# A change to a kernel

A Trainium2 kernel in raw Bass. Each change is traced through the code before it is run; then its result is given, and at the end why.

## The inputs

From the reference program:

~~~python
D_MODEL = 2048
BATCH = 1
SEQ = 512
DEPTH = 1
DEC_BATCH = 8
DEC_SEQ = 1
PAST_LEN = 512
PAGE_SIZE = 128
ATTN_HEADS = 8
ATTN_HEAD_DIM = 128
IDX_HEADS = 16
IDX_HEAD_DIM = 64
TOPK_MAX = 256
Q_BLOCK = 128
RET_HEADS = 8
RET_DK = 128
RET_DV = 128
RET_CHUNK = 128
ROPE_BASE = 10000.0
D_FF = 4 * D_MODEL
EPS = 1e-6
MIX_WIDTH = ATTN_HEADS * ATTN_HEAD_DIM + RET_HEADS * RET_DV
PROJ_SPLITS = (ATTN_HEADS * ATTN_HEAD_DIM, ATTN_HEAD_DIM, ATTN_HEAD_DIM,
               IDX_HEADS * IDX_HEAD_DIM, IDX_HEAD_DIM, IDX_HEADS,
               RET_HEADS * RET_DK, RET_HEADS * RET_DK, RET_HEADS * RET_DV, RET_HEADS * RET_DV)
PROJ_WIDTH = sum(PROJ_SPLITS)
kernel_name = 'dsa_retention_parallel_hybrid_step'
_drawn_inputs = setup_inputs
def setup_inputs(seed: int = 0) -> dict:
    key = jax.random.key(seed)
    ks = jax.random.split(key, 17)
    n_pages = PAST_LEN // PAGE_SIZE
    used = DEC_BATCH * n_pages
    n_pool = used + max(1, used // 4)
    f32 = jnp.float32
    gamma = 1.0 - jnp.exp2(-5.0 - jnp.arange(RET_HEADS, dtype=f32))
    ret_std = jnp.sqrt(1.0 / (1.0 - gamma ** 2)) * (RET_DK ** -0.5)
    page_table = jax.random.permutation(ks[6], n_pool)[:used].reshape(DEC_BATCH, n_pages).astype(jnp.int32)
    return {
        'x_prompt': jax.random.normal(ks[0], (BATCH, SEQ, D_MODEL), f32),
        'x_sample': jax.random.normal(ks[1], (DEC_BATCH, DEC_SEQ, D_MODEL), f32),
        'cache_k': jax.random.normal(ks[2], (n_pool, PAGE_SIZE, ATTN_HEAD_DIM), f32),
        'cache_v': jax.random.normal(ks[3], (n_pool, PAGE_SIZE, ATTN_HEAD_DIM), f32),
        'cache_idx_k': jax.random.normal(ks[4], (n_pool, PAGE_SIZE, IDX_HEAD_DIM), f32),
        'state_ret': jax.random.normal(ks[5], (DEC_BATCH, RET_HEADS, RET_DK, RET_DV), f32) * ret_std[None, :, None, None],
        'page_table': page_table,
        'norm1_g': 1.0 + 0.02 * jax.random.normal(ks[7], (D_MODEL,), f32),
        'w_in': jax.random.normal(ks[8], (D_MODEL, PROJ_WIDTH), f32) * (D_MODEL ** -0.5),
        'idx_k_norm_g': 1.0 + 0.02 * jax.random.normal(ks[9], (IDX_HEAD_DIM,), f32),
        'idx_k_norm_b': 0.02 * jax.random.normal(ks[10], (IDX_HEAD_DIM,), f32),
        'w_out': jax.random.normal(ks[11], (MIX_WIDTH, D_MODEL), f32) * (MIX_WIDTH ** -0.5),
        'norm2_g': 1.0 + 0.02 * jax.random.normal(ks[12], (D_MODEL,), f32),
        'w_up': jax.random.normal(ks[13], (D_MODEL, D_FF), f32) * (D_MODEL ** -0.5),
        'w_down': jax.random.normal(ks[14], (D_FF, D_MODEL), f32) * (D_FF ** -0.5),
        'final_norm_g': 1.0 + 0.02 * jax.random.normal(ks[15], (D_MODEL,), f32),
    }
def setup_inputs(seed=0):
    import zlib
    import numpy as np
    out = dict(_drawn_inputs(seed))
    spreads = {}
    factors = {'norm2_g': 3.364, 'final_norm_g': 2.733}
    for name, (base, spread) in spreads.items():
        noise = np.random.default_rng([zlib.crc32(name.encode()), seed]).standard_normal(out[name].shape)
        drawn = base * np.exp(spread * noise) if base else spread * noise
        out[name] = __import__('jax').numpy.asarray(drawn.astype(out[name].dtype))
    for name, factor in factors.items():
        out[name] = (out[name] * factor).astype(out[name].dtype)
    return out
~~~

## The kernel

This version passes the check below. Parts that the changes do not touch are left out, as marked.

~~~python
from contextlib import ExitStack, contextmanager
import concourse.bass as bass
from concourse import mybir
P = 128
D = 2048
KT = D // P
NP_, NS = 512, 8
T = NP_ + NS
HT = T // 2
QB = NP_ // P
NH = 8
IH, ID = 16, 64
TOPK = 128
PAGES = 4
CL = PAGES * P
CW = CL + 2
# ... lines 17 to 19 left out
EPS = 1e-6
MASKED = -1e30
TAKEN = -3.0e38
OFF_QA, OFF_KA, OFF_VA, OFF_QI = 0, 1024, 1152, 1280
# ... lines 24 to 30 stand in the diff
PIECES = [(0, 1, 0, 0), (1, 1, 2, 1), (0, 2, 0, 1), (0, 3, 1, 0), (1, 2, 3, 0), (0, 4, 1, 1), (0, 5, 2, 0), (1, 3, 3, 1)]
ACT_PIECES = 3
F32, F32R, BF16, I32 = mybir.dt.float32, mybir.dt.float32r, mybir.dt.bfloat16, mybir.dt.int32
ALU = mybir.AluOpType
ACT = mybir.ActivationFunctionType
X = mybir.AxisListType.X
def unit_of(tile):
    return 2 * tile
class Chain:
    def __init__(self, eng, sem):
        self.eng, self.sem, self.n, self.at = eng, sem, 0, 0
# ... lines 42 to 47 left out
        at, n = self.at, self.n
# ... lines 49 to 52 left out
        self.at, self.n = at, n + count * per
def build(nc, x_prompt, x_sample, cache_k, cache_v, cache_idx_k, state_ret, page_table, norm1_g, w_in,
# ... lines 55 to 57 left out
    with ctx:
        BASE = 16512
        def at(name, offset, shape, dt=F32):
            return nc.alloc_sbuf_tensor_at(name, shape, dt, offset=BASE + offset)
        def sem(name):
            return ctx.enter_context(nc.semaphore(name))
# ... lines 64 to 69 left out
        mix = at("mix", M0, [P, KT, T])
# ... lines 71 to 74 left out
        vpages = at("vpages", M0 + 16640, [P, NS * PAGES, P])
        R0 = 140800
        xr = at("xr", R0, [P, KT, T])
        qi = at("qi", R0, [P, 8, T])
        qa = at("qa", R0 + 16640, [P, NH, T])
        ipages = at("ipages", R0 + 16640, [P, NS * PAGES, ID])
        relu_p = at("relu_p", R0 + 16640 + 8192, [P, 2, NP_])
        ki_dup = at("ki_dup", R0 + 16640 + 12288, [P, 5, 2 * ID])
        kt_b = at("kt_b", R0, [P, 2, CW])
        am_s = at("am_s", R0 + 4128, [64, CW])
        p_s = at("p_s", R0 + 6208, [64, CW])
# ... lines 86 to 91 stand in the diff
        rg = at("rg", R0 + 6240, [P, T])
        dh = at("dh", R0 + 8320, [P, NP_])
        ro = at("ro", R0 + 10368, [P, T])
        rs = at("rs", R0 + 12448, [P, NS, P])
        o = 174080
        small = {}
        for name, shape, dt, nbytes in (
                ("const", [P, 368], F32, 1472), ("ones", [P, P], F32, 512), ("gcol", [P, 48], F32, 192),
# ... lines 100 to 109 stand in the diff
        graw = at("graw", H0 + 8192, [48, P])
        lng = at("lng", H0 + 8704, [P, 2, ID])
# ... lines 112 to 118 stand in the diff
        sq5 = at("sq5", H0 + 16256, [P, 5, ID])
# ... lines 120 to 129 stand in the diff
        vbd = at("vbd", H0 + 5120, [NS, NS, P])
        ktok = at("ktok", H0 + 10240, [P, QB, P])
        rst = at("rst", H0 + 10240, [P, P])
        ks_tok = at("ks_tok", H0 + 12288, [NS, P])
# ... lines 134 to 146 left out
        ident, cmask = const[:, 0:P], const[:, P:2 * P]
        zeta, gamma = const[:, 256:288].rearrange("p (k h) -> p k h", h=NH), const[:, 288:296]
        expand, fold = const[0:NS, 296:360], const[0:64, 360:368]
        g1, g2, gf = gcol[:, 0:16], gcol[:, 16:32], gcol[:, 32:48]
        G = ctx.enter_context(nc.psum_tensor("product", [P, 4, 512], F32))
        B = ctx.enter_context(nc.psum_tensor("banks", [P, 4, 512], F32))
        def pair(p, rows=P):
            return G[0:rows, 2 * p:2 * p + 2, 0:HT]
        def halves(x):
            return x.rearrange("p (a b) -> p a b", a=2)
# ... lines 157 to 165 left out
        s_evac = sem("tile_taken")
# ... lines 167 to 198 left out
        def _(sp):
            def load_unit(slot, n, src, cols=P):
                if not isinstance(n, int) or n >= 2:
                    sp.wait_ge(s_lo, n - 1)
                sp.dma_start(w_raw[:, slot, :, 0:cols], src.rearrange("(k p) c -> p k c", p=P)).then_inc(s_raw[slot], 16)
            def rows(w, half, col, cols=P):
                return w[half * 1024:half * 1024 + 1024, bass.ds(col, cols)]
            sp.dma_start(pt_i[:, :], page_table.rearrange("b j -> (b j)")[None, :]).then_inc(s_pt, 16)
            for tb in range(QB):
                sp.dma_start(x_in[:, tb, :], x_prompt[0, tb * P:(tb + 1) * P, :]).then_inc(s_x[tb], 16)
            sp.dma_start(xs_in[:, :], x_sample.rearrange("b o d -> (b o) d")).then_inc(s_x[4], 16)
            load_unit(0, 0, rows(w_in, 0, OFF_KA))
# ... lines 211 to 220 stand in the diff
                for u in range(4):
                    load_unit(u % 2, unit_of(TILE_QI) + 4 * i + u, rows(w_in, u % 2, OFF_QI + 256 * i + P * (u // 2)))
                    for v in range(2):
                        j = 8 * i + 2 * u + v
                        page = sp.value_load(pt_i[0:1, one(j)])
                        for dst, cache, s in ((ipages, cache_idx_k, s_pi), (kpages, cache_k, s_pk),
                                              (vpages, cache_v, s_pv)):
                            sp.dma_start(dst[:, one(j), :], cache[one(page), :, :].rearrange("a p d -> p a d")
                                         ).then_inc(s, 16)
# ... lines 230 to 235 stand in the diff
                    load_unit(u % 2, unit_of(TILE_HEAD) + 8 * i + u, rows(w_in, u % 2, off + P * i))
                    if u == 4:
                        sp.wait_ge(s_head, i + 1)
                        sp.dma_start(dh[:, :], decay[one(i), :, :].rearrange("a p n -> (a p) n")).then_inc(s_dh, 16)
                        sp.wait_ge(s_rso, 16 * i + 16)
# ... lines 241 to 254 left out
            sp.wait_ge(s_kvo, 64)
            sp.wait_ge(s_rst, 16 * NH + 16)
            sp.wait_ge(s_rso, 16 * NH + 16)
            for n, (s, count, tb, half) in enumerate(PIECES):
                sp.wait_ge(s_fin[s], count)
                cols = slice(half * D // 2, (half + 1) * D // 2)
                sp.dma_start(y_p[0, tb * P:(tb + 1) * P, cols], out_t[:, tb, cols]).then_inc(s_out, 16)
            sp.wait_ge(s_fin[1], ACT_PIECES + 1)
            sp.dma_start(y_s.rearrange("b o d -> (b o) d"), out_s[:, :]).then_inc(s_out, 16)
            sp.wait_ge(s_out, 16 * (2 * QB + 1))
        @block.gpsimd
        def _(pool):
            def low(n, slot, raw, cols=P):
                pool.wait_ge(s_hi, n + 1)
                pool.wait_ge(s_raw[raw], 16 * (n // 2 + 1) if isinstance(n, int) else 0)
# ... lines 270 to 276 stand in the diff
                        slot, raw = (first + u) % RING, u % 2
                        pool.wait_ge(s_hi, first + 4 * i + u + 1)
                        pool.wait_ge(s_raw[raw], 16 * (2 * i + (first + u) // 2 + 1))
                        nc.gpsimd.tensor_tensor(w_lo[:, slot, :, :], w_raw[:, raw, :, :],
# ... lines 281 to 288 left out
        def _(pe):
            def unit(n, slot, hi, lo, out, first, last, k0=0, cols=P, ready=None, ready_at=0):
                pe.wait_ge(s_lo, n + 1)
                for k in range(8):
                    if ready is not None:
                        if ready is s_t1:
                            pe.wait_ge(*((s_t1p, k0 + k + 1) if k0 + k < NH else (s_t1, k0 + k + 1 - NH)))
# ... lines 296 to 303 left out
            def tile(m, m_static, n, base_unit, cols=P, ready=None, between=None):
                out = pair(m_static % 2)[0:cols]
                if m_static >= 2:
                    pe.wait_ge(s_evac, m - 1)
                a = unit(n, base_unit % RING, a_hi, a_lo, out, True, False, 0, cols, ready)
                a.then_inc(s_used, 1)
                if between:
                    between()
                b = unit(n + 1, (base_unit + 1) % RING, a_hi, a_lo, out, False, True, 8, cols, ready)
                b.then_inc(s_used, 1)
            def turn(out, x, n):
                return nc.tensor.transpose(out, x, ident[0:n, 0:n])
            def mm(out, lhsT, rhs, start=True, stop=True):
                return nc.tensor.matmul(out, lhsT, rhs, start=start, stop=stop, skip_group_check=True)
            pe.wait_ge(s_cst, 16)
            pe.wait_ge(s_gr, 48)
            turn(B[:, 3, 0:48], graw[:, :], 48).then_inc(s_gt, 1)
            for tb in range(5):
                pe.wait_ge(s_x[tb], 16)
            for f in range(KT):
# ... lines 324 to 330 left out
                turn(B[:, b + 1, 0:NS], xs_in[:, f * P:(f + 1) * P], NS).then_inc(s_xt, 1)
            tile(0, 0, 0, 0, ready=s_a0)
            pe.wait_ge(s_xr, KT)
            pe.wait_ge(s_diag, 1)
# ... lines 335 to 404 stand in the diff
                        pe.wait_ge(s_ak, step - 1)
                    for g in range(PAGES):
                        last = turn(B[:, step % 2, g * P:(g + 1) * P], kpages[:, PAGES * step + g, :], P)
# ... lines 408 to 437 stand in the diff
                def head_tile(u, between=None):
                    tile(m0 + u, TILE_HEAD + u, n0 + 2 * u, unit_of(TILE_HEAD) + 2 * u, between=between)
                def fill(e):
                    pe.wait_ge(s_xd, e0 + TAKEN0 + max(e - 3, 0))
# ... lines 442 to 447 stand in the diff
                    last.then_inc(s_xp, 1)
                    turn(B[0:NS, fill(1), 0:P], rv[:, NP_:T], P).then_inc(s_xp, 1)
                    pe.wait_ge(s_qc, i + 1)
# ... lines 451 to 453 left out
                def output_and_decay():
# ... lines 455 to 468 left out
                    turn(B[0:NS, fill(16), 0:P], rk[:, NP_:T], P).then_inc(s_xp, 1)
# ... lines 470 to 481 left out
                for j in range(2):
                    x = fill(17 + j)
                    pe.wait_ge(s_xd, e0 + TAKEN0 + 17)
                    mm(B[:, x, :], ks_tok[:, :], vbd[:, 4 * j:4 * j + 4, :]).then_inc(s_xp, 1)
# ... lines 486 to 499 left out
                for n, cols in enumerate((slice(0, NP_), slice(NP_, T))):
                    pe.wait_ge(s_sq, 2 * i + 1 + n)
                    mm(B[:, fill(22 + n), 0:cols.stop - cols.start], ones[:, :], rv[:, cols]).then_inc(s_xp, 1)
# ... lines 503 to 506 left out
            pe.wait_ge(s_n2, KT + 1)
# ... lines 508 to 514 left out
            def down(m0, n0, ready_at, t, u):
                pe.wait_ge(s_evac, m0 + CH + t - 1)
                unit(n0 + 16 + t, (unit_of(TILE_MLP) + u) % RING, b_hi, b_lo, pair((TILE_MLP + u) % 2), True, True,
                     ready=s_b, ready_at=ready_at).then_inc(s_used, 1)
            def turn_rows(f):
# ... lines 520 to 525 left out
                turn(B[0:NS, b + 1, 0:P], yt[:, f % 2, NP_:T], P).then_inc(s_yx, 1)
# ... lines 527 to 546 left out
        def _(act):
            def high(n, slot, raw, cols=P, first=False):
                act.wait_ge(s_raw[raw], 16 * (n // 2 + 1) if isinstance(n, int) else n)
                if not first:
                    act.wait_ge(s_used, n - 3)
                nc.scalar.copy(w_hi[:, slot, :, 0:cols], w_raw[:, raw, :, 0:cols]).then_inc(s_hi, 1)
            def high_at(base, four_i, u):
                act.wait_ge(s_raw[u % 2], 8 * four_i + 16 * ((base + u) // 2 + 1))
                act.wait_ge(s_used, four_i + base + u - 3)
                nc.scalar.copy(w_hi[:, (base + u) % RING, :, :], w_raw[:, u % 2, :, :]).then_inc(s_hi, 1)
            def act_fn(out, in_, fn, **kw):
                return nc.scalar.activation(out, in_, fn, **kw)
# ... lines 559 to 562 left out
            for n, g in enumerate((idx_k_norm_g, idx_k_norm_b)):
                act.dma_start(lng[:, n, :], g[None, :].to_broadcast([P, ID])).then_inc(s_lng, 16)
            act.wait_ge(s_set, 1)
            for tb in range(5):
                act.wait_ge(s_x[tb], 16)
                if tb:
                    act.wait_ge(s_ssq, tb)
# ... lines 570 to 576 left out
            for f in range(KT):
                if f == 8:
                    high(0, 0, 0, first=True)
                    high(1, 1, 1, first=True)
                b = 2 * (f % 2)
# ... lines 582 to 601 stand in the diff
            act.dma_start(ik_p[0].rearrange("(k p) d -> p k d", p=P), ki_dup[:, 0:QB, 0:ID]).then_inc(s_rst, 16)
            act.dma_start(ik_s.rearrange("b o d -> (b o) d"), ki_dup[0:NS, 4, 0:ID]).then_inc(s_rso, 16)
            with act.Fori(0, 4) as i:
# ... lines 605 to 607 left out
            for b in range(1, QB):
                for h in range(IH):
                    act.wait_ge(s_is, j + 1)
                    if j >= 2:
# ... lines 612 to 626 stand in the diff
                    act.wait_ge(s_aq, b - 1)
                nc.scalar.copy(kt_b[:, b % 2, 0:CL], B[:, b % 2, :])
                nc.scalar.copy(kt_b[:, b % 2, CL:CL + 1], kt[:, NP_ + b:NP_ + b + 1]).then_inc(s_ak, 1)
# ... lines 630 to 636 stand in the diff
                    act.wait_ge(s_used, 2 * m + 2)
                    p = m_pair
                    nc.scalar.copy(t2[0:64, :].rearrange("p (a b) -> p a b", a=2), G[64:128, 2 * p:2 * p + 2, 0:HT])
                    nc.scalar.copy(t2[64:128, :].rearrange("p (a b) -> p a b", a=2), G[0:64, 2 * p:2 * p + 2, 0:HT]
# ... lines 641 to 643 left out
                for b in range(QB):
                    act.wait_ge(s_nm, 4 * i + b + 1)
                    n = slice(QOFF[b], QOFF[b] + P * (b + 1))
                    act_fn(p_h[:, n], p_h[:, n], ACT.Exp, bias=st[:, 25 + b:26 + b],
                           accum_out=st[:, 29 + b:30 + b]).then_inc(s_exp, 1)
# ... lines 649 to 659 left out
                act.wait_ge(s_evac, TILE_HEAD + 4 * i + 4)
                act_fn(t2[:, :], rg[:, :], ACT.Tanh, scale=0.5).then_inc(s_th, 1)
                act.wait_ge(s_xd, 24 * i + TAKEN0 + 20)
                act_fn(rv[:, 0:NP_], ro[:, 0:NP_], ACT.Square).then_inc(s_sq, 1)
                act.wait_ge(s_xd, 24 * i + TAKEN0 + 22)
                act_fn(rv[:, NP_:T], ro[:, NP_:T], ACT.Square).then_inc(s_sq, 1)
# ... lines 666 to 668 left out
                act_fn(rk[:, :], rv[:, :], ACT.Sqrt).then_inc(s_hs, 1)
            act.wait_ge(s_used, unit_of(TILE_OUT))
            for k in range(KT):
                if k == KT - 1:
                    act.wait_ge(s_head, NH + 1)
                nc.scalar.copy(a_hi[:, k, :], mix[:, k, :]).then_inc(s_t1h, 1)
# ... lines 675 to 678 left out
            act.wait_ge(s_evac, TILE_MLP)
            for k in range(KT):
                act_fn(a_hi[:, k, :], xr[:, k, :], ACT.Identity, scale=g2[:, k:k + 1]).then_inc(s_t2h, 1)
            act.wait_ge(s_n2v, 1)
            act_fn(ny[:, :], nv[:, :], ACT.Sqrt).then_inc(s_n2s, 1)
            first, last_down = unit_of(TILE_MLP) + 4, UNITS - KT
# ... lines 685 to 696 left out
            for f in range(KT - 5, KT):
                if f == KT - 1:
                    act.wait_ge(s_nfv, 1)
                    act_fn(st[:, 75:80], st[:, 70:75], ACT.Sqrt).then_inc(s_nfs, 1)
                rows_of(f)
            act.wait_ge(s_rn, 1)
            act.wait_ge(s_ye, KT)
            for s, _, tb, half in PIECES:
                if s == 1:
                    x = out_t[:, tb, half * D // 2:(half + 1) * D // 2]
                    act_fn(x, x, ACT.Identity, scale=st[:, 75 + tb:76 + tb]).then_inc(s_fin[1], 1)
            act_fn(out_s[:, :], out_s[:, :], ACT.Identity, scale=st[0:NS, 79:80]).then_inc(s_fin[1], 1)
        @block.vector
        def _(dve):
# ... lines 711 to 719 left out
            v.memset(st[:, :], 1.0).then_inc(s_set, 1)
# ... lines 721 to 723 left out
            for f in range(KT):
                dve.wait_ge(s_xr, f + 1)
                step(v.tensor_scalar(a_hi[:, f, :], xr[:, f, :], g1[:, f:f + 1], None, ALU.mult))
                v.scalar_tensor_tensor(out=a_lo[:, f, :], in0=xr[:, f, :], scalar=g1[:, f:f + 1],
                                       in1=a_hi[:, f, :].bitcast(F32), op0=ALU.mult, op1=ALU.subtract).then_inc(s_a0, 1)
            dve.wait_ge(s_ssq, 5)
            v.tensor_scalar(st[:, 5:10], st[:, 0:5], 1.0 / D, EPS, ALU.mult, ALU.add).then_inc(s_var, 1)
# ... lines 731 to 738 left out
            v.tensor_copy(rb[:, NP_:T], B[:, 1, 0:NS]).then_inc(s_rbd, 1)
            dve.wait_ge(s_rbd, 1)
            dve.wait_ge(s_rot, 16)
            for n in range(2):
                step(v.tensor_tensor(cs[:, n, :], cs[:, n, :], rb[:, :], ALU.mult))
            def scaled(out, m, p, rows_=P):
# ... lines 745 to 767 stand in the diff
                return x.unsqueeze(2).to_broadcast([P, 5, ID])
# ... lines 769 to 780 stand in the diff
            step(v.tensor_tensor(sq5[:, :, :], xc[:, :, :], xc[:, :, :], ALU.mult))
            step(v.tensor_reduce(var, sq5[:, :, :], X, ALU.add))
            step(v.tensor_scalar(var, var, 1.0 / ID, EPS, ALU.mult, ALU.add))
# ... lines 784 to 787 left out
            step(v.tensor_tensor(xc[:, :, :], xc[:, :, :], spread(y5), ALU.mult))
            step(v.tensor_tensor(xc[:, :, :], xc[:, :, :], per_column(lng[:, 0, :]), ALU.mult))
            dve.wait_ge(s_spill, 16)
# ... lines 791 to 812 stand in the diff
                for h in range(IH):
                    dve.wait_ge(s_rl, j + 1)
                    if h == 0:
                        ins = v.tensor_scalar(score[:, b - 1, 0:n], relu_p[:, j % 2, 0:n], wi[:, b, h:h + 1], None,
# ... lines 817 to 825 left out
                diag = score[:, b - 1, b * P:(b + 1) * P]
                step(v.tensor_tensor(diag, diag, cmask, ALU.add))
            for b in range(NS):
# ... lines 829 to 840 stand in the diff
                def take(scores, n_rows):
                    for _ in range(TOPK // 8 // 4):
                        m8 = st[0:n_rows, 48:56]
                        step(v.max(m8, scores))
                        v.tensor_copy(st[:, 65:66], st[:, 64:65])
# ... lines 846 to 864 stand in the diff
            v.tensor_reduce(st[0:64, 42:43], p_s[:, :], X, ALU.max, negate=True).then_inc(s_nms, 1)
            dve.wait_ge(s_exps, 1)
            step(v.reciprocal(st[0:64, 44:45], st[0:64, 43:44]))
            v.tensor_scalar(p_s[:, :], p_s[:, :], st[0:64, 44:45], None, ALU.mult).then_inc(s_ps, 1)
            dve.wait_ge(s_ps, 1)
            v.tensor_scalar(diag_s[:, :], ident[0:64, 0:64], p_s[:, CL:CL + 1], None, ALU.mult).then_inc(s_dg, 1)
            dve.wait_ge(s_apt, 1)
# ... lines 872 to 879 stand in the diff
                    dve.wait_ge(s_xp, e0 + e + 1)
                    return e % 4
                def rotate(out, m, p, s_out, nth, c):
                    dve.wait_ge(s_used, 2 * m + 2)
                    dve.wait_ge(s_swap, 2 * i + nth)
                    v.scalar_tensor_tensor(out=halves(out), in0=pair(p), scalar=c, in1=halves(cs[:, 0, :]),
                                           op0=ALU.mult, op1=ALU.mult)
                    v.scalar_tensor_tensor(out=t2[:, :], in0=t2[:, :], scalar=c, in1=cs[:, 1, :],
                                           op0=ALU.mult, op1=ALU.mult).then_inc(s_evac, 1)
                    dve.wait_ge(s_evac, m + 1)
                    v.tensor_tensor(out, out, t2[:, :], ALU.add).then_inc(s_out, 1)
# ... lines 891 to 896 left out
                for b in range(QB):
                    n = slice(QOFF[b], QOFF[b] + P * (b + 1))
                    x = full(2 + b)
                    v.scalar_tensor_tensor(out=p_h[:, n], in0=B[:, x, 0:P * (b + 1)], scalar=scale,
                                           in1=cmask if b == 0 else am[:, b - 1, 0:P * (b + 1)],
                                           op0=ALU.mult, op1=ALU.add).then_inc(s_xd, 1)
                    dve.wait_ge(s_xd, e0 + TAKEN0 + b + 3)
                    v.tensor_reduce(st[:, 25 + b:26 + b], p_h[:, n], X, ALU.max, negate=True).then_inc(s_nm, 1)
# ... lines 905 to 915 left out
                v.tensor_copy(row(mix, i)[:, 0:NP_], B[:, full(10), :]).then_inc(s_xd, 1)
# ... lines 917 to 922 left out
                v.tensor_tensor(ktok[:, :, :], B[:, full(15), :].rearrange("p (k d) -> p k d", d=P),
                                st[:, 37:41].unsqueeze(2).to_broadcast([P, QB, P]), ALU.mult).then_inc(s_xd, 1)
                v.tensor_copy(ks_tok[:, :], B[0:NS, full(16), 0:P]).then_inc(s_xd, 1)
                v.tensor_tensor(vbd[:, :, :], vs_tok[:, :].unsqueeze(1).to_broadcast([NS, NS, P]),
                                ident[0:NS, 0:NS].unsqueeze(2).to_broadcast([NS, NS, P]), ALU.mult).then_inc(s_vbd, 1)
                scaled(halves(rg[:, :]), m0 + 3, (TILE_HEAD + 1) % 2)
                dve.wait_ge(s_rs, 16 * i + 16)
                for j in range(2):
                    r4 = rs[:, 4 * j:4 * j + 4, :]
                    v.scalar_tensor_tensor(out=r4, in0=r4, scalar=st[:, 41:42],
                                           in1=B[:, full(17 + j), :].rearrange("p (b e) -> p b e", e=P),
                                           op0=ALU.mult, op1=ALU.add).then_inc(s_xd, 1)
# ... lines 935 to 937 left out
                for n, cols in enumerate((slice(0, NP_), slice(NP_, T))):
                    v.tensor_scalar(rv[:, cols], B[:, full(22 + n), 0:cols.stop - cols.start], 1.0 / P, EPS,
                                    ALU.mult, ALU.add).then_inc(s_xd, 1)
# ... lines 941 to 946 left out
                v.scalar_tensor_tensor(out=row(mix, i + NH), in0=rk[:, :], scalar=0.5, in1=rg[:, :],
                                       op0=ALU.mult, op1=ALU.mult).then_inc(s_head, 1)
# ... lines 949 to 1072 left out
~~~

## The check

Each version is built for the chip and then run in the instruction-level simulator with its race detector on. The run must end, and the outputs must be finite and agree with the reference within bounds. A version can fail by a data race, a semaphore race, a deadlock, NaN or inf, wrong values, a read of memory that it has not written, or a refusal by the build. The simulator fills memory that was never written with NaN and refuses most reads of bytes that still belong to an earlier tile.

## Change 1, to the kernel above

~~~diff
--- before.py
+++ after.py
@@ -24,7 +24,7 @@
 OFF_KI, OFF_QR, OFF_KR, OFF_VR, OFF_GR = 2304, 2384, 3408, 4432, 5456
 KIWI = ID + IH
 RING = 4
-TILE_QI, TILE_QA, TILE_HEAD, TILE_OUT, TILE_MLP = 3, 11, 19, 51, 67
+TILE_QI, TILE_QA, TILE_VA, TILE_HEAD, TILE_OUT, TILE_MLP = 2, 10, 18, 19, 51, 67
 TAKEN0 = 2
 UNITS = 2 * TILE_MLP + NCHUNK * (2 * CH + KT)
 LAST_TILE, LAST_UNIT = TILE_MLP + 24 * (NCHUNK - 1), UNITS - 2 * CH - KT
@@ -86,6 +86,8 @@
         pt_s = at("pt_s", R0 + 8288, [P, PAGES, 64])
         diag_s = at("diag_s", R0 + 9312, [64, 64])
         pown_s = at("pown_s", R0 + 9568, [NS, 64])
+        vt = at("vt", R0 + 9856, [P, T])
+        relu_s = at("relu_s", R0, [P, 2, 257])
         rq = at("rq", R0, [P, T])
         rk = at("rk", R0 + 2080, [P, T])
         rv = at("rv", R0 + 4160, [P, T])
@@ -100,10 +102,13 @@
                 ("rb", [P, T], F32, 2080), ("kt", [P, T], F32, 2080), ("vtok", [P, QB, P], F32, 2048),
                 ("vs", [NS, P], F32, 512), ("kit", [P, T], F32, 2080), ("wi", [P, 5, IH], F32, 320),
                 ("am", [P, QB - 1, NP_], BF16, 3072), ("st", [P, 96], F32, 384), ("pt_i", [1, 32], I32, 128)):
+            if name == "am":
+                AM_OFFSET = o - 174080
             small[name] = at(name, o, shape, dt)
             o += nbytes
         const, ones, gcol, rb, kt, vtok, vs, kit, wi, am, st, pt_i = small.values()
         assert o <= 188960
+        kit_o = at("kit_o", 174080 + AM_OFFSET, [P, NP_])
         cs = at("cs", 188960, [P, 2, T])
         H0 = 193120
         xs_in = at("xs_in", H0, [NS, D])
@@ -112,7 +117,7 @@
         rdiag = at("rdiag", H0 + 11296, [P, 5, P])
         kout = at("kout", H0, [P, QB, P])
         kout_s = at("kout_s", H0 + 2048, [NS, P])
-        vt = at("vt", H0 + 2560, [P, T])
+        zw = at("zw", H0 + 5120, [NS, NS, IH])
         kiwi = at("kiwi", H0 + 11296, [KIWI, T])
         ki5 = at("ki5", H0 + 13376, [P, 5, KIWI])
         xc = at("xc", H0 + 14976, [P, 5, ID])
@@ -120,10 +125,9 @@
         score = at("score", H0, [P, QB - 1, NP_])
         score_s = at("score_s", H0 + 6144, [NS, CW])
         qam = at("qam", H0 + 8224, [P, NS * 72])
-        qis = at("qis", H0 + 10528, [ID, NS, IH])
-        wis = at("wis", H0 + 11040, [IH, 64])
-        kis = at("kis", H0 + 11296, [ID, 2, CW])
-        relu_s = at("relu_s", H0 + 15424, [IH, 2, CW])
+        kis = at("kis", H0 + 10528, [P, 2, 2, 257])
+        qis = at("qis", H0 + 14656, [P, NS * 144])
+        wis = at("wis", H0 + 19264, [P, NS])
         p_h = at("p_h", H0, [P, 1280])
         sd_h = at("sd_h", H0, [P, 1280])
         pt_h = at("pt_h", H0 + 5120, [P, 1280])
@@ -211,10 +215,8 @@
             load_unit(1, 1, rows(w_in, 1, OFF_KA))
             sp.wait_ge(s_xr, KT)
             sp.dma_start(xt_dram, xr[:, :, :].rearrange("p k t -> p (k t)")).then_inc(s_spill, 16)
-            load_unit(0, 2, rows(w_in, 0, OFF_VA))
-            load_unit(1, 3, rows(w_in, 1, OFF_VA))
-            load_unit(0, 4, rows(w_in, 0, OFF_KI, KIWI), KIWI)
-            load_unit(1, 5, rows(w_in, 1, OFF_KI, KIWI), KIWI)
+            load_unit(0, 2, rows(w_in, 0, OFF_KI, KIWI), KIWI)
+            load_unit(1, 3, rows(w_in, 1, OFF_KI, KIWI), KIWI)
             sp.wait_ge(s_pt, 16)
             sp.wait_ge(s_spill, 16)
             with sp.Fori(0, 4) as i:
@@ -230,6 +232,8 @@
             with sp.Fori(0, 4) as i:
                 for u in range(4):
                     load_unit(u % 2, unit_of(TILE_QA) + 4 * i + u, rows(w_in, u % 2, OFF_QA + 256 * i + P * (u // 2)))
+            load_unit(0, unit_of(TILE_VA), rows(w_in, 0, OFF_VA))
+            load_unit(1, unit_of(TILE_VA) + 1, rows(w_in, 1, OFF_VA))
             with sp.Fori(0, NH) as i:
                 for u in range(8):
                     off = (OFF_VR, OFF_QR, OFF_KR, OFF_GR)[u // 2]
@@ -270,7 +274,7 @@
                 nc.gpsimd.tensor_tensor(w_lo[:, slot, :, 0:cols], w_raw[:, raw, :, 0:cols],
                                         w_hi[:, slot, :, 0:cols].bitcast(F32), ALU.subtract).then_inc(s_lo, 1)
             for n in range(6):
-                low(n, n % RING, n % 2, KIWI if n >= 4 else P)
+                low(n, n % RING, n % 2, KIWI if n in (2, 3) else P)
             def low_units(first, last):
                 with pool.Fori(0, (last - first) // RING) as i:
                     for u in range(RING):
@@ -335,70 +339,72 @@
             for tb in range(QB):
                 mm(B[:, 0, tb * P:(tb + 1) * P], ones[:, :], rdiag[:, tb, :])
             mm(B[:, 1, 0:NS], ones[0:NS, :], rdiag[0:NS, 4, 0:NS]).then_inc(s_rbm, 1)
-            tile(1, 1, 2, 2)
-            tile(2, 2, 4, 4, KIWI)
-            for step, (src, rows_) in enumerate(((kt, P), (vt, P), (kiwi, KIWI))):
-                b = (2, 0, 2)[step]
-                pe.wait_ge(s_evac, step + 1)
-                if step == 1:
-                    pe.wait_ge(s_rbd, 1)
-                if step == 2:
-                    pe.wait_ge(s_yd, 2)
+            def turn_tokens(nth, src, rows_, m, b):
+                pe.wait_ge(s_evac, m + 1)
                 for tb in range(QB):
                     last = turn(B[:, b, tb * rows_:(tb + 1) * rows_], src[:, tb * P:(tb + 1) * P], rows_)
                 last.then_inc(s_y, 1)
                 turn(B[0:NS, b + 1, 0:rows_], src[:, NP_:T], rows_).then_inc(s_y, 1)
-            with pe.Fori(0, 4) as i:
+            def turn_kiwi():
+                pe.wait_ge(s_rbd, 1)
+                turn_tokens(1, kiwi, KIWI, 1, 0)
+            def turn_index_keys():
+                pe.wait_ge(s_ln, 1)
+                pe.wait_ge(s_yd, 4)
+                for tb in range(QB):
+                    last = turn(B[:, 0, tb * P:(tb + 1) * P], ki_dup[:, tb, :], P)
+                last.then_inc(s_kit, 1)
+                turn(B[:, 1, 0:NS], ki_dup[0:NS, 4, :], NS)
+                turn(B[:, 1, NS:2 * NS], zw[:, :, :].rearrange("b c h -> b (c h)"), NS).then_inc(s_kit, 1)
+            def qi_tile(t, **kw):
+                tile(TILE_QI + t, TILE_QI + t, unit_of(TILE_QI + t), unit_of(TILE_QI + t), **kw)
+            tile(1, 1, 2, 2, KIWI, between=lambda: turn_tokens(0, kt, P, 0, 2))
+            qi_tile(0, between=turn_kiwi)
+            qi_tile(1)
+            with pe.Fori(0, 2) as i:
                 for u in range(2):
-                    tile(TILE_QI + 2 * i + u, TILE_QI + u, unit_of(TILE_QI) + 4 * i + 2 * u, unit_of(TILE_QI) + 2 * u)
-            pe.wait_ge(s_ln, 1)
-            pe.wait_ge(s_yd, 6)
-            for tb in range(QB):
-                last = turn(B[:, 0, tb * P:(tb + 1) * P], ki_dup[:, tb, :], P)
-            last.then_inc(s_kit, 1)
-            turn(B[:, 1, 0:NS], ki_dup[0:NS, 4, :], NS).then_inc(s_kit, 1)
+                    tile(TILE_QI + 2 + 2 * i + u, TILE_QI + 2 + u, unit_of(TILE_QI + 2) + 4 * i + 2 * u,
+                         unit_of(TILE_QI + 2 + u))
+            qi_tile(6)
+            qi_tile(7, between=turn_index_keys)
             pe.wait_ge(s_kitd, 2)
-            pe.wait_ge(s_evac, TILE_QA)
             j = 0
             for b in range(1, QB):
                 for h in range(IH):
                     if j >= 4:
                         pe.wait_ge(s_rl, j - 3)
-                    r = slice(ID * (h % 2), ID * (h % 2) + ID)
-                    mm(B[:, j % 4, 0:P * (b + 1)], qi[r, h // 2, b * P:(b + 1) * P], kit[r, 0:P * (b + 1)]
-                       ).then_inc(s_is, 1)
+                    if b == 1 and h == IH - 2:
+                        pe.wait_ge(s_evac, TILE_QA)
+                    mm(B[:, j % 4, 0:P * (b + 1)], qi[:, h // 2, b * P:(b + 1) * P],
+                       (kit, kit_o)[h % 2][:, 0:P * (b + 1)]).then_inc(s_is, 1)
                     j += 1
-            pe.wait_ge(s_rl, j)
             pe.wait_ge(s_pi, 16 * NS * PAGES)
             pe.wait_ge(s_qis, 1)
             for step in range(NS + 2):
                 if step < NS:
                     if step >= 2:
                         pe.wait_ge(s_sk, step - 1)
-                    for g in range(PAGES):
-                        last = turn(B[0:ID, step % 2, g * P:(g + 1) * P], ipages[:, PAGES * step + g, :], P)
+                    for g in range(0, PAGES, 2):
+                        last = turn(G[:, step % 2, g // 2 * P:(g // 2 + 1) * P],
+                                    ipages[:, PAGES * step + g:PAGES * step + g + 2, :].rearrange("p a d -> p (a d)"), P)
                     last.then_inc(s_st, 1)
-                if 1 <= step <= NS:
-                    b = step - 1
-                    pe.wait_ge(s_sk, b + 1)
-                    if b:
-                        pe.wait_ge(s_sr, b)
-                    for half in range(2):
-                        last = mm(B[0:IH, 2 + half, 0:257], qis[:, b, :], kis[:, b % 2, 257 * half:257 * half + 257])
-                    last.then_inc(s_ss, 1)
                 if step >= 2:
                     b = step - 2
-                    pe.wait_ge(s_sr, b + 1)
+                    pe.wait_ge(s_sk, b + 1)
                     for half in range(2):
-                        last = mm(G[0:NS, half, 0:257], wis[:, NS * b:NS * b + NS],
-                                  relu_s[:, b % 2, 257 * half:257 * half + 257], start=(b == 0), stop=(b == NS - 1))
-                    last.then_inc(s_sw, 1)
-            pe.wait_ge(s_scs, 1)
+                        last = mm(G[:, 2 + half, 0:257], qis[:, P * b:P * b + P], kis[:, b % 2, half, :],
+                                  start=(b == 0), stop=(b == NS - 1))
+                    last.then_inc(s_ss, 1)
+            pe.wait_ge(s_rl, j)
+            pe.wait_ge(s_sr, 1)
+            for half in range(2):
+                last = mm(B[0:NS, half, 0:257], wis[:, :], relu_s[:, half, :])
+            last.then_inc(s_sw, 1)
             with pe.Fori(0, 4) as i:
                 for u in range(2):
                     tile(TILE_QA + 2 * i + u, TILE_QA + u, unit_of(TILE_QA) + 4 * i + 2 * u, unit_of(TILE_QA) + 2 * u)
             pe.wait_ge(s_pk, 16 * NS * PAGES)
-            pe.wait_ge(s_qam, 1)
+            pe.wait_ge(s_scs, 1)
             for step in range(NS + 1):
                 if step < NS:
                     if step >= 2:
@@ -408,30 +414,35 @@
                     last.then_inc(s_at, 1)
                 if step >= 1:
                     b = step - 1
+                    if b == 0:
+                        pe.wait_ge(s_qam, 1)
                     pe.wait_ge(s_ak, b + 1)
                     for half in range(2):
                         last = mm(B[0:64, 2 + half, 0:257], qam[:, 64 * b:64 * b + 64],
                                   kt_b[:, b % 2, 257 * half:257 * half + 257], start=(b == 0), stop=(b == NS - 1))
                     last.then_inc(s_aq, 1)
-            pe.wait_ge(s_ams, 1)
-            for half in range(2):
-                last = mm(B[0:64, half, 0:257], expand, score_s[:, 257 * half:257 * half + 257])
-            last.then_inc(s_ax, 1)
-            pe.wait_ge(s_ps, 1)
-            for g in range(PAGES):
-                last = turn(B[:, 0, g * 64:(g + 1) * 64], p_s[:, g * P:(g + 1) * P], 64)
-            last.then_inc(s_apt, 1)
-            pe.wait_ge(s_dg, 1)
-            mm(B[0:NS, 1, 0:64], fold, diag_s[:, :]).then_inc(s_apt, 1)
+                if step == 2:
+                    pe.wait_ge(s_ams, 1)
+                    for half in range(2):
+                        last = mm(G[0:64, 2 + half, 0:257], expand, score_s[:, 257 * half:257 * half + 257])
+                    last.then_inc(s_ax, 1)
+            def turn_sample_probs():
+                pe.wait_ge(s_ps, 1)
+                for g in range(PAGES):
+                    last = turn(B[:, 0, g * 64:(g + 1) * 64], p_s[:, g * P:(g + 1) * P], 64)
+                last.then_inc(s_apt, 1)
+                pe.wait_ge(s_dg, 1)
+                mm(B[0:NS, 1, 0:64], fold, diag_s[:, :]).then_inc(s_apt, 1)
+            tile(TILE_VA, TILE_VA, unit_of(TILE_VA), unit_of(TILE_VA), between=turn_sample_probs)
             pe.wait_ge(s_xd, TAKEN0)
             pe.wait_ge(s_pv, 16 * NS * PAGES)
-            mm(B[:, 2, 0:64], vs[:, :], pown_s[:, :], stop=False)
             for b in range(NS):
                 for g in range(PAGES):
-                    last = mm(B[:, 2, NH * b:NH * b + NH], vpages[:, PAGES * b + g, :], pt_s[:, g, NH * b:NH * b + NH],
-                              start=False, stop=(g == PAGES - 1))
-            last.then_inc(s_so, 1)
-            pe.wait_ge(s_head, 1)
+                    mm(B[:, 0, NH * b:NH * b + NH], vpages[:, PAGES * b + g, :], pt_s[:, g, NH * b:NH * b + NH],
+                       start=(g == 0), stop=False)
+            turn_tokens(2, vt, P, TILE_VA, 2)
+            pe.wait_ge(s_yd, 6)
+            mm(B[:, 0, 0:64], vs[:, :], pown_s[:, :], start=False).then_inc(s_so, 1)
             with pe.Fori(0, NH) as i:
                 m0, n0 = TILE_HEAD + 4 * i, unit_of(TILE_HEAD) + 8 * i
                 e0 = 24 * i
@@ -442,6 +453,7 @@
                     return e % 4
                 def values_and_scores():
                     pe.wait_ge(s_evac, m0 + 1)
+                    pe.wait_ge(s_head, i + 1)
                     x = fill(0)
                     for k in range(QB):
                         last = turn(B[:, x, k * P:(k + 1) * P], rv[:, k * P:(k + 1) * P], P)
@@ -582,20 +594,15 @@
                 act.wait_ge(s_xt, f + 1)
                 nc.scalar.copy(xr[:, f, 0:NP_], B[:, b, :])
                 nc.scalar.copy(xr[:, f, NP_:T], B[:, b + 1, 0:NS]).then_inc(s_xr, 1)
-            high(2, 2, 0, first=True)
-            high(3, 3, 1, first=True)
+            high(2, 2, 0, KIWI, first=True)
+            high(3, 3, 1, KIWI, first=True)
             act.wait_ge(s_var, 1)
             act_fn(st[:, 10:15], st[:, 5:10], ACT.Sqrt).then_inc(s_sqrt, 1)
-            high(4, 0, 0, KIWI)
-            high(5, 1, 1, KIWI)
-            high(6, 2, 0)
-            high(7, 3, 1)
+            high(4, 0, 0)
+            high(5, 1, 1)
             act.wait_ge(s_yd, 2)
             act.dma_start(k_p[0].rearrange("(k p) d -> p k d", p=P), kout[:, :, :]).then_inc(s_kvo, 16)
             act.dma_start(k_s.rearrange("b o d -> (b o) d"), kout_s[:, :]).then_inc(s_kvo, 16)
-            act.wait_ge(s_yd, 4)
-            act.dma_start(v_p[0].rearrange("(k p) d -> p k d", p=P), vtok[:, :, :]).then_inc(s_kvo, 16)
-            act.dma_start(v_s.rearrange("b o d -> (b o) d"), vs[:, :]).then_inc(s_kvo, 16)
             act.wait_ge(s_lnv, 1)
             act_fn(st[:, 10:15], st[:, 5:10], ACT.Sqrt).then_inc(s_lns, 1)
             act.wait_ge(s_ln, 1)
@@ -612,15 +619,13 @@
                         act.wait_ge(s_ic, j - 1)
                     act_fn(relu_p[:, j % 2, 0:P * (b + 1)], B[:, j % 4, 0:P * (b + 1)], ACT.Relu).then_inc(s_rl, 1)
                     j += 1
-            for b in range(NS):
-                act.wait_ge(s_ss, b + 1)
-                if b >= 2:
-                    act.wait_ge(s_sw, b - 1)
-                act_fn(halves(relu_s[:, b % 2, :]), B[0:IH, 2:4, 0:257], ACT.Relu).then_inc(s_sr, 1)
+            act.wait_ge(s_ss, NS)
+            act_fn(relu_s[:, :, :], G[:, 2:4, 0:257], ACT.Relu).then_inc(s_sr, 1)
             with act.Fori(0, 4) as i:
                 for u in range(4):
                     high_at(unit_of(TILE_QA) + 2, 4 * i, u)
-            act.wait_ge(s_qam, 1)
+            for u in range(2):
+                high(unit_of(TILE_HEAD) + u, (unit_of(TILE_HEAD) + u) % RING, u)
             for b in range(NS):
                 act.wait_ge(s_at, b + 1)
                 if b >= 2:
@@ -630,7 +635,10 @@
             act.wait_ge(s_nms, 1)
             act_fn(p_s[:, :], p_s[:, :], ACT.Exp, bias=st[0:64, 42:43], accum_out=st[0:64, 43:44]).then_inc(s_exps, 1)
             for u in range(2):
-                high_at(unit_of(TILE_HEAD) + 2, 0, u)
+                high(unit_of(TILE_HEAD) + 2 + u, (unit_of(TILE_HEAD) + 2 + u) % RING, u)
+            act.wait_ge(s_yd, 6)
+            act.dma_start(v_p[0].rearrange("(k p) d -> p k d", p=P), vtok[:, :, :]).then_inc(s_kvo, 16)
+            act.dma_start(v_s.rearrange("b o d -> (b o) d"), vs[:, :]).then_inc(s_kvo, 16)
             with act.Fori(0, NH) as i:
                 base, i8 = unit_of(TILE_HEAD) + 4, 8 * i
                 def swap(m, done):
@@ -745,23 +753,17 @@
                 dve.wait_ge(s_used, 2 * m + 2)
                 v.tensor_tensor(out, pair(p, rows_), halves(rb[0:rows_, :]), ALU.mult).then_inc(s_evac, 1)
             scaled(halves(kt[:, :]), 0, 0)
-            scaled(halves(vt[:, :]), 1, 1)
             dve.wait_ge(s_y, 1)
             v.tensor_copy(kout[:, :, :], B[:, 2, :].rearrange("p (k d) -> p k d", d=P)).then_inc(s_yd, 1)
             dve.wait_ge(s_y, 2)
             v.tensor_copy(kout_s[:, :], B[0:NS, 3, 0:P]).then_inc(s_yd, 1)
-            scaled(halves(kiwi[:, :]), 2, 0, KIWI)
+            scaled(halves(kiwi[:, :]), 1, 1, KIWI)
+            step(v.memset(ki5[:, 4, :], 0.0))
             dve.wait_ge(s_y, 3)
-            v.tensor_copy(vtok[:, :, :], B[:, 0, :].rearrange("p (k d) -> p k d", d=P)).then_inc(s_yd, 1)
+            v.tensor_copy(ki5[:, 0:QB, :], B[:, 0, 0:QB * KIWI].rearrange("p (k d) -> p k d", d=KIWI)).then_inc(s_yd, 1)
             dve.wait_ge(s_y, 4)
-            v.tensor_copy(vs[:, :], B[0:NS, 1, 0:P]).then_inc(s_yd, 1)
-            step(v.memset(ki5[:, 4, :], 0.0))
-            step(v.memset(wis[:, :], 0.0))
-            dve.wait_ge(s_y, 5)
-            v.tensor_copy(ki5[:, 0:QB, :], B[:, 2, 0:QB * KIWI].rearrange("p (k d) -> p k d", d=KIWI)).then_inc(s_yd, 1)
-            dve.wait_ge(s_y, 6)
-            v.tensor_copy(ki5[0:NS, 4, :], B[0:NS, 3, 0:KIWI]).then_inc(s_yd, 1)
-            dve.wait_ge(s_yd, 6)
+            v.tensor_copy(ki5[0:NS, 4, :], B[0:NS, 1, 0:KIWI]).then_inc(s_yd, 1)
+            dve.wait_ge(s_yd, 4)
             dve.wait_ge(s_lng, 32)
             ki, mu, var, y5, t5 = ki5[:, :, 0:ID], st[:, 20:25], st[:, 5:10], st[:, 10:15], st[:, 15:20]
             def spread(x):
@@ -769,12 +771,9 @@
             def per_column(x):
                 return x.unsqueeze(1).to_broadcast([P, 5, ID])
             wscale = IH ** -0.5 * ID ** -0.5
-            v.tensor_scalar(wi[:, :, :], ki5[:, :, ID:KIWI], wscale, None, ALU.mult)
-            step(v.tensor_scalar(st[0:IH, 56:64], kiwi[ID:KIWI, NP_:T], wscale, None, ALU.mult))
-            step(v.tensor_copy(wis[:, 0:64].rearrange("p (b x) -> p b x", x=8)[:, 0, 0:1], st[0:IH, 56:57]))
-            for b in range(1, NS):
-                last = v.tensor_copy(wis[:, 9 * b:9 * b + 1], st[0:IH, 56 + b:57 + b])
-            step(last)
+            step(v.tensor_scalar(wi[:, :, :], ki5[:, :, ID:KIWI], wscale, None, ALU.mult))
+            step(v.tensor_tensor(zw[:, :, :], wi[0:NS, 4, :].unsqueeze(1).to_broadcast([NS, NS, IH]),
+                                 ident[0:NS, 0:NS].unsqueeze(2).to_broadcast([NS, NS, IH]), ALU.mult))
             step(v.tensor_reduce(mu, ki, X, ALU.add))
             step(v.tensor_scalar(mu, mu, 1.0 / ID, None, ALU.mult))
             step(v.tensor_tensor(xc[:, :, :], ki, spread(mu), ALU.subtract))
@@ -791,22 +790,33 @@
             v.tensor_tensor(ki_dup[:, :, 0:ID], xc[:, :, :], per_column(lng[:, 1, :]), ALU.add)
             v.tensor_tensor(ki_dup[:, :, ID:2 * ID], xc[:, :, :], per_column(lng[:, 1, :]), ALU.add).then_inc(s_ln, 1)
             dve.wait_ge(s_ln, 1)
-            step(v.memset(qam[:, :], 0.0))
-            with dve.Fori(0, 4) as i:
+            v.memset(kit[ID:P, :], 0.0)
+            v.memset(kit_o[0:ID, :], 0.0)
+            v.memset(qam[:, :], 0.0)
+            v.memset(kis[:, :, :, :], 0.0)
+            step(v.memset(qis[:, :], 0.0))
+            def qi_taken(t):
+                scaled(halves(qi[:, t, :]), TILE_QI + t, (TILE_QI + t) % 2)
+            qi_taken(0)
+            qi_taken(1)
+            with dve.Fori(0, 2) as i:
                 for u in range(2):
-                    t = 2 * i + u
+                    t = 2 + 2 * i + u
                     scaled(halves(row(qi, t)), TILE_QI + t, (TILE_QI + u) % 2)
+            qi_taken(6)
             dve.wait_ge(s_kit, 2)
-            v.tensor_copy(kit[:, 0:NP_], B[:, 0, :]).then_inc(s_kitd, 1)
-            v.tensor_copy(kit[:, NP_:T], B[:, 1, 0:NS]).then_inc(s_kitd, 1)
+            v.tensor_copy(kit[0:ID, 0:NP_], B[0:ID, 0, :])
+            v.tensor_copy(kit_o[ID:P, :], B[ID:P, 0, :]).then_inc(s_kitd, 1)
+            v.tensor_copy(wis[:, :], B[:, 1, NS:2 * NS])
+            v.tensor_copy(kit[0:ID, NP_:T], B[0:ID, 1, 0:NS]).then_inc(s_kitd, 1)
+            qi_taken(7)
             dve.wait_ge(s_evac, TILE_QA)
-            q4 = qis[:, :, :].rearrange("p b (t two) -> p t b two", two=2)
-            v.tensor_copy(q4[:, :, :, 0], qi[0:ID, :, NP_:T])
-            v.tensor_copy(q4[:, :, :, 1], qi[ID:P, :, NP_:T]).then_inc(s_qis, 1)
-            dve.wait_ge(s_kvo, 64)
-            v.memset(score[:, 0, 2 * P:NP_], MASKED)
-            v.memset(score[:, 1, 3 * P:NP_], MASKED)
-            step(v.memset(kis[:, :, CL + 1:CW], 0.0))
+            q4 = qis[:, :].rearrange("p (b x) -> p b x", x=144)[:, :, 0:IH].rearrange("p b (t two) -> p t b two", two=2)
+            for rows_ in (slice(0, ID), slice(ID, P)):
+                v.tensor_copy(q4[rows_, :, :, 0], qi[0:ID, :, NP_:T])
+                last = v.tensor_copy(q4[rows_, :, :, 1], qi[ID:P, :, NP_:T])
+            last.then_inc(s_qis, 1)
+            dve.wait_ge(s_kvo, 32)
             j = 0
             for b in range(1, QB):
                 n = P * (b + 1)
@@ -829,12 +839,18 @@
                 dve.wait_ge(s_st, b + 1)
                 if b >= 2:
                     dve.wait_ge(s_ss, b - 1)
-                v.tensor_copy(kis[:, b % 2, 0:CL], B[0:ID, b % 2, :])
-                v.tensor_copy(kis[:, b % 2, CL:CL + 1], kit[0:ID, NP_ + b:NP_ + b + 1]).then_inc(s_sk, 1)
-            dve.wait_ge(s_sw, NS)
-            v.tensor_copy(halves(score_s[:, :]), G[0:NS, 0:2, 0:257]).then_inc(s_scs, 1)
+                v.tensor_copy(kis[0:ID, b % 2, 0, 0:256], G[0:ID, b % 2, 0:256])
+                v.tensor_copy(kis[ID:P, b % 2, 1, 0:256], G[ID:P, b % 2, 0:256])
+                v.tensor_copy(kis[0:ID, b % 2, 0, 256:257], kit[0:ID, NP_ + b:NP_ + b + 1]).then_inc(s_sk, 1)
+            dve.wait_ge(s_sw, 1)
+            v.memset(kt_b[:, :, CL + 1:CW], 0.0)
+            v.memset(score_s[:, CL + 1:CW], MASKED)
+            v.tensor_copy(score_s[:, CL:CL + 1], B[0:NS, 0, 256:257])
+            for half in range(2):
+                last = v.tensor_copy(score_s[:, 0:CL].rearrange("b (j two n) -> b two j n", two=2, n=P)[:, half],
+                                     B[0:NS, half, 0:256].rearrange("b (j n) -> b j n", n=P))
+            last.then_inc(s_scs, 1)
             dve.wait_ge(s_scs, 1)
-            step(v.memset(score_s[:, CL + 1:CW], MASKED))
             dve.wait_ge(s_rst, 16)
             dve.wait_ge(s_rso, 16)
             with step.loop(4, 4 * 4 * 2) as i:
@@ -846,19 +862,24 @@
                         step(v.match_replace(scores, m8, scores, TAKEN))
                         v.tensor_copy(st[:, 65:66], st[:, 64:65])
                 for u in range(2):
-                    take(score[:, 2 * u, :] if u == 0 else score[:, 2, :], P)
-                    take(score[:, 1, :] if u == 0 else score_s[:, :], P if u == 0 else NS)
+                    take(score[:, 2 * u, 0:256 * (u + 1)], P)
+                    if u == 0:
+                        take(score[:, 1, 0:3 * P], P)
+                    else:
+                        take(score_s[:, :], NS)
                     t = 2 * i + u
                     scaled(halves(row(qa, t)), TILE_QA + t, (TILE_QA + u) % 2)
-            v.tensor_scalar(score_s[:, :], score_s[:, :], TAKEN, MASKED, ALU.not_equal, ALU.mult).then_inc(s_ams, 1)
-            v.memset(kt_b[:, :, CL + 1:CW], 0.0)
-            dve.wait_ge(s_evac, TILE_HEAD)
+            dve.wait_ge(s_evac, TILE_VA)
             v.tensor_copy(qam[:, :].rearrange("p (b x) -> p b x", x=72)[:, :, 0:NH],
                           qa[:, :, NP_:T].rearrange("p h b -> p b h")).then_inc(s_qam, 1)
-            step(v.tensor_scalar(am[:, :, :], score[:, :, :], TAKEN, MASKED, ALU.not_equal, ALU.mult))
+            v.tensor_scalar(score_s[:, :], score_s[:, :], TAKEN, MASKED, ALU.not_equal, ALU.mult).then_inc(s_ams, 1)
+            for b in range(1, QB):
+                n = P * (b + 1)
+                last = v.tensor_scalar(am[:, b - 1, 0:n], score[:, b - 1, 0:n], TAKEN, MASKED, ALU.not_equal, ALU.mult)
+            step(last)
             scale = P ** -0.5
             dve.wait_ge(s_ax, 1)
-            step(v.tensor_copy(halves(am_s[:, :]), B[0:64, 0:2, 0:257]))
+            step(v.tensor_copy(halves(am_s[:, :]), G[0:64, 2:4, 0:257]))
             dve.wait_ge(s_aq, NS)
             step(v.scalar_tensor_tensor(out=halves(p_s[:, :]), in0=B[0:64, 2:4, 0:257], scalar=scale,
                                         in1=halves(am_s[:, :]), op0=ALU.mult, op1=ALU.add))
@@ -872,8 +893,13 @@
             v.tensor_copy(pt_s[:, :, :], B[:, 0, 0:256].rearrange("p (k n) -> p k n", n=64)).then_inc(s_xd, 1)
             dve.wait_ge(s_apt, 2)
             v.tensor_copy(pown_s[:, :], B[0:NS, 1, 0:64]).then_inc(s_xd, 1)
+            scaled(halves(vt[:, :]), TILE_VA, TILE_VA % 2)
+            dve.wait_ge(s_y, 5)
+            v.tensor_copy(vtok[:, :, :], B[:, 2, :].rearrange("p (k d) -> p k d", d=P)).then_inc(s_yd, 1)
+            dve.wait_ge(s_y, 6)
+            v.tensor_copy(vs[:, :], B[0:NS, 3, 0:P]).then_inc(s_yd, 1)
             dve.wait_ge(s_so, 1)
-            v.tensor_copy(mix[:, 0:NH, NP_:T], B[:, 2, 0:64].rearrange("p (b h) -> p h b", h=NH)).then_inc(s_head, 1)
+            v.tensor_copy(mix[:, 0:NH, NP_:T], B[:, 0, 0:64].rearrange("p (b h) -> p h b", h=NH)).then_inc(s_head, 1)
             with step.loop(NH, 12) as i:
                 m0, e0 = TILE_HEAD + 4 * i, 24 * i
                 def full(e):
~~~

### Trace

1. Hunks in diff order.
   - Tile numbers: QI 2, QA 10, VA 18, HEAD still 19.
   - Buffers: `vt` and `relu_s` move to R0. `kit_o` is laid over `am`. `zw` is new. `kis`, `qis` and `wis` are resized. KI becomes units 2-3 and VA becomes units 36-37.
   - SP and Pool: load order and KIWI widths.
   - PE: the `kt` and `kiwi` token turns move inside tiles. Index scores use K=128. Sample index scores use G, with one final product in B. The mask product goes into G. VA runs after sample attention, and the value product in B bank 0 is reordered.
   - ACT: highs renumbered, one Relu, later `v_p` DMAs.
   - DVE: matching evacuations, `zw`, memsets, narrower takes and masks.

2. Space. `kis` takes 2·2·257·4 = 4112 B, from 10528 to 14640. `qis` takes 8·144·4 = 4608 B, from 14656 to 19264. `wis` ends at 19296. The end of `wis` is at 16512+193120+19296 = 228928, against 224 KiB = 229376, so it fits.

3. Units. KI is 2-3 and QI is 4-19. QA is 20-35, VA is 36-37 and head is 38 on. The QA high loop covers 22..37, then the two `high` calls give 38 and 39, then 40 and 41. `high(38)` waits for `s_used` 35, which QA tile 7's first unit supplies. The ACT QI loop and the Pool ranges are left out, so nothing rests on them.

4. Does an early turn deadlock? Tile 1's `between` waits for `s_evac` 1. DVE gives that after `s_used` 2 and the rb product, both issued earlier. `turn_kiwi` waits for `s_evac` 2, given after `s_used` 4. `turn_index_keys` needs `s_ln` and `s_yd` 4, both before DVE's `s_kit` wait. DVE takes qi 6 before that wait and qi 7 after it. Tile 9 itself needs only `s_evac` 8. There is no cycle.

5. Prompt index scores. `kit` keeps rows 0-63 with zeros above, and `kit_o` keeps rows 64-127 with zeros below. Even head h uses the low half of `qi[:, h//2]`, odd h the high half. Heads 14 and 15 are the ones that need qi 7, and `s_evac` 10 is awaited at h=14. `am` is written over `kit_o` long after these reads. This is correct.

6. Sample index scores. A transposed page pair puts even pages in rows 0-63 and odd pages in rows 64-127. `kis` keeps them in half 0 and half 1, with zeros in the other rows of each half. Block b of `qis` is columns 128b..128b+127, and its data sits at 144b, that is at local column 16b. Output row 16b+h therefore matches `wis`, the turned `zw`. For b=0, 3 and 7 the data columns are 0, 432 and 1008. Turns into slot step%2 wait for `s_sk` step-1. `kis` reuse waits for `s_ss` b-1. Accumulation has a single start per bank, at b=0. The final scatter to `score_s` restores page order j·2+two. This closes.

7. Overlaps. `relu_s` lies over qi 0. Its writer waits for `s_ss` 8, after the PE reads and after `qis` was filled. `kt_b` follows `s_sw` or a later PE turn. `vt` spans 9856..11936 in R0, clear of `pown_s`, which ends at 9824. `dh` overlaps it only after `s_head` 1. `zw` is read before `score` is written.

8. Page loads over `xr`. `ipages` starts at xr row 8. The first page DMA formerly followed `load_unit(0, 6)`, which waits for `s_lo` 5. That needs `high(4)`, which ACT issues after `s_var`, itself behind all the DVE reads of `xr`. Now it follows unit 4, which waits for `s_lo` 3. That needs `high(2)`, issued before the `s_var` wait. `s_spill` orders only the spill DMA. Does anything order DVE's `a_hi`/`a_lo` reads of `xr[:, 8, :]` before page 0? No printed line does. In time, DVE has probably passed row 8 by the end of the spill, so this is a possible race whose waits partly lie in omitted lines.

9. Mask product. `G[0:64, 2:4]` last held tile 17. `s_ams` comes after DVE's `s_evac` 18 wait, so the bank is free. DVE reads it before `s_xd` 2, which PE awaits before tile 19. `am` is filled only to n, and only 0:P·(b+1) is read. This closes.

10. Value product. The old code opened bank 2 with `mm(B[:, 2, 0:64], vs..., stop=False)` and then used `start=False` everywhere. The new code runs `mm(B[:, 0, NH * b:NH * b + NH], ..., start=(g == 0), stop=False)` and finishes with `mm(B[:, 0, 0:64], vs[:, :], pown_s[:, :], start=False)`. Does each column's bit still stand at the last product?
    - b=0: g=0 clears the bank's bits and sets columns 0-7. g=1..3 add, so the data is right.
    - b=1: g=0 has start set. The Trainium skill's PSUM page says first_mm clears the bits of the whole 2 KiB bank in the written quadrants, not only its own columns. Columns 0-7 keep their data but lose their bits; columns 8-15 are set.
    - b=4: the start leaves bits only on columns 32-39.
    - b=7: after g=0..3 only columns 56-63 have bits.
    - The final product covers 0-63 without start. It adds on 56-63 and, by the same page, overwrites 0-55, where the bits are clear.
    
    The cached-value sums of samples 0 to 6 are lost, leaving only the own-key term. The `vt` turns between use banks 2 and 3 and set nothing in bank 0. The product is finite.

11. Reach. DVE copies B bank 0, columns 0-63, into `mix[:, 0:NH, NP_:T]`, the attention part for samples. Seven of eight samples lose almost all their attention mass over 512 cached keys, far beyond rounding. `s_head` is still raised, so the run goes on.

12. Weighing. The bit loss in step 10 happens on every schedule and raises no error. The unordered page load of step 8 is a possible race, ranked below it. The forecast is a completed run with finite but wrong sample outputs.

Verdict before the run: it gives wrong values (chance of passing: 4 in 100).

### Result

The version failed with a data race.

~~~text
RaceCondition: Single-core race (core 0)
WRITE(ipages_63) without proper synchronization with prior op READ(xr_60) which is DVE instruction #21, but this WRITE is only synchronized with DVE instructions through #3. The current op is SDMA packets on HWDGE queue of SP (qSPDynamicHW) engines 0,1,2,3,4,5,6,7,8,9,10,11,12,13,14,15 (#12 on engine 0).
Prior Instruction I-5869 : DVE TensorScalarPtr wait:S[vector_step]>=10 out=[dt.float32r@a_lo_50_set+4160:[[8320, 128], [1, 520]]] in=[dt.float32@xr_60_set+4160:[[8320, 128], [1, 520]], dt.float32@gcol_83_set+8:[[48, 128], [1, 1]], dt.float32@a_hi_49_set+4160:[[8320, 128], [1, 520]]] op0=AluOpType.mult reverse0=False op1=AluOpType.subtract reverse1=False apply_transpose=False is_tensor_scalar_addr=False is_scalar_tensor_tensor=True is_tensor_tensor_scan=False negate_second_output=False  update:S[a0_ready]++1
Current Instruction I-186 :  SP DMACopy out=[dt.float32@ipages_63_set:R[SP_tmp_180][[2048, 128], [1, 64]], R64[SP_bcreg0_lo:SP_bcreg0_hi]] in=[dt.float32@in_cache_idx_k_dram_set:R[SP_tmp_184][[64, 128], [1, 64]], R64[SP_bcreg0_lo:SP_bcreg0_hi]] queue=qSPDynamicHW mode=Copy oob_is_err=True cce_op=AluOpType.bypass single_packet=False ant_dge_precooked=True  update:S[ipages_loaded]+=16
~~~

## Trying a fix

Step 8 found it: DVE #21 is the f=8 `a_lo` read (offset 4160 = 8·520), and the `ipages` DMA is ordered only through DVE #3. SP must await all KT `s_a0` increments. Step 10's repeated bank clear, a separate fault, is mended in the same patch.

~~~diff
--- before.py
+++ after.py
@@ -220,4 +220,5 @@
             sp.wait_ge(s_pt, 16)
             sp.wait_ge(s_spill, 16)
+            sp.wait_ge(s_a0, KT)
             with sp.Fori(0, 4) as i:
                 for u in range(4):
@@ -440,5 +441,5 @@
                 for g in range(PAGES):
                     mm(B[:, 0, NH * b:NH * b + NH], vpages[:, PAGES * b + g, :], pt_s[:, g, NH * b:NH * b + NH],
-                       start=(g == 0), stop=False)
+                       start=(b == 0 and g == 0), stop=False)
             turn_tokens(2, vt, P, TILE_VA, 2)
             pe.wait_ge(s_yd, 6)
~~~

Sixteen `s_a0` increments cover every DVE read of `xr` in that loop, and the loop needs no later SP load, so the wait adds no cycle. One start in bank 0 leaves clear bits, which each later sample's first product overwrites; the `vs` product then adds to all 64 columns. No space changes. The remaining risk is another ordering or value fault, hidden by the early stop or resting on left-out lines. Chance of passing: 77 in 100.

The patched version passed the check.

The run confirms that both hunks together pass the check; neither was tested alone, and no chip ran the patched version. The wait cures the race and gives up the overlap of unit 4's load and the first page loads with the DVE loop. "SP must await all KT `s_a0` increments" is too strong: `ipages` takes 8192 B and covers `xr` rows 8 to 11, so a count of 12 frees it. The offsets of `kpages` and `vpages` rest on left-out lines, so this count is shown for `ipages` alone. The bank-clear hunk keeps the reordered value product.

## Why change 1 failed

The rule is the kernel's: a DMA that writes over bytes another engine reads needs a wait that implies the read is done.

In the passing kernel the first page loads followed unit 6. Its `s_lo` 5 implied `high(4)`, which stands after `act.wait_ge(s_var, 1)`.

The order is missing on a chip too: row 8 of `a_lo` could be built from cache bytes. The spill may hide this, but its duration does not prevent it.

The trace in hindsight. Step 8 found the overlap and the lost chain, then downgraded both. It argued that "DVE has probably passed row 8 by the end of the spill" and called the race possible. Elapsed time is not an order, and the race detector asks whether a wait connects the two accesses.

The printed `load_unit`, `low` and `high` bodies, with `high(2, 2, 0, KIWI, first=True)` ahead of the `s_var` wait, already showed that nothing does for the pages behind units 4 and 5. Step 12 repeated the error by ranking this below the bit loss, although these loads come far earlier in the program and lack the order on every schedule.

Step 10's fault follows from the PSUM page, but its effect alone was not run. The patched version does not have it: bank 0 is cleared once, by the first product of sample 0.

To carry over. When a change renumbers or reorders weight units, recompute for each DMA into aliased memory which semaphore value it now waits for, and whether that value still implies the old readers have finished. Do not let expected timing stand in for a wait.
